# A change to a kernel

A Trainium2 kernel in Tile for eight cores. Each change is traced through the code before it is run; then its result is given, and at the end why.

## The inputs

From the reference program:

~~~python
D_MODEL = 1024
BATCH = 1
SEQ = 2048
DEPTH = 2
DEC_BATCH = 1
DEC_SEQ = 512
PAST_LEN = 128
HEAD_DIM = 64
N_HEADS = D_MODEL // HEAD_DIM
N_KV_HEADS = N_HEADS // 4
GROUP = N_HEADS // N_KV_HEADS
ATTN_WIDTH = N_HEADS * HEAD_DIM
KV_WIDTH = N_KV_HEADS * HEAD_DIM
ATTN_IN_WIDTH = 2 * ATTN_WIDTH + 2 * KV_WIDTH
WINDOW = 128
BLOCK = 128
NUM_BUCKETS = 32
MAX_DISTANCE = 128
N_FGROUPS = 4
FGROUP_CH = D_MODEL // N_FGROUPS
FOURIER_WIDTH = D_MODEL
RMS_EPS = 1e-6
N_MIXERS = 2
N_ATTN_LAYERS = (DEPTH + 1) // 2
N_FOURIER_LAYERS = DEPTH // 2
kernel_name = "hybrid_window_gqa_fnet_encoder"
_drawn_inputs = setup_float32
def setup_float32(seed: int = 0) -> dict:
    key = jax.random.key(0)
    ks = jax.random.split(key, 12)
    f32 = jnp.float32
    return {
        "x_prompt": jax.random.normal(ks[0], (BATCH, SEQ, D_MODEL), f32),
        "x_sample": jax.random.normal(ks[1], (DEC_BATCH, DEC_SEQ, D_MODEL), f32),
        "rel_bias": 0.5 * jax.random.normal(ks[2], (NUM_BUCKETS, N_HEADS), f32),
        "attn_norm": 1.0 + 0.02 * jax.random.normal(ks[3], (N_ATTN_LAYERS, D_MODEL), f32),
        "attn_w_in": jax.random.normal(ks[4], (N_ATTN_LAYERS, D_MODEL, ATTN_IN_WIDTH), f32) * D_MODEL ** -0.5,
        "attn_w_out": jax.random.normal(ks[5], (N_ATTN_LAYERS, ATTN_WIDTH, D_MODEL), f32) * ATTN_WIDTH ** -0.5,
        "attn_sink": 0.5 * jax.random.normal(ks[6], (N_ATTN_LAYERS, N_HEADS), f32),
        "fourier_norm": 1.0 + 0.02 * jax.random.normal(ks[7], (N_FOURIER_LAYERS, D_MODEL), f32),
        "fourier_w_gate": jax.random.normal(ks[8], (N_FOURIER_LAYERS, D_MODEL, FOURIER_WIDTH), f32) * D_MODEL ** -0.5,
        "fourier_w_out": jax.random.normal(ks[9], (N_FOURIER_LAYERS, FOURIER_WIDTH, D_MODEL), f32) * FOURIER_WIDTH ** -0.5,
        "final_norm": 1.0 + 0.02 * jax.random.normal(ks[10], (D_MODEL,), f32),
    }
def setup_float32(seed=0):
    import zlib
    import numpy as np
    out = dict(_drawn_inputs(seed))
    spreads = {}
    factors = {'attn_norm': 8.0, 'attn_sink': 8.0, 'fourier_norm': 36.032, 'final_norm': 8.532}
    for name, (base, spread) in spreads.items():
        noise = np.random.default_rng([zlib.crc32(name.encode()), seed]).standard_normal(out[name].shape)
        drawn = base * np.exp(spread * noise) if base else spread * noise
        out[name] = __import__('jax').numpy.asarray(drawn.astype(out[name].dtype))
    for name, factor in factors.items():
        out[name] = (out[name] * factor).astype(out[name].dtype)
    return out
def setup_inputs():
    return {k: jnp.asarray(v).astype(jnp.bfloat16) for k, v in setup_float32(0).items()}
~~~

## The kernel

This version passes the check below.

~~~python
import functools
import math
from contextlib import ExitStack
import ml_dtypes
import numpy as np
from concourse import bass, mybir
from concourse.kernels.custom_comms.operand import DstId, remote_transfer
from concourse.libnrt import (
    TRN2_NUM_CORES_PER_NODE,
    PhysicalAddress,
    get_dma_mask_from_physical,
    logical_to_physical_core_id,
)
AF = mybir.ActivationFunctionType
ALU = mybir.AluOpType
BF = mybir.dt.bfloat16
F16 = mybir.dt.float16
F32 = mybir.dt.float32
GROUP = [list(range(8))]
BIG = 1e30
def input_shard_spec():
    rows = (None, ("core_a", "core_b", "hbm"), None)
    return {"x_prompt": rows, "x_sample": rows}
@functools.cache
def _physical(node_parity):
    return tuple(logical_to_physical_core_id(lg, node_parity, trn_type="TRN2") for lg in range(TRN2_NUM_CORES_PER_NODE))
@functools.cache
def _route(node_parity, phys, to_rank_of):
    table = _physical(node_parity)
    logical = table.index(phys)
    rank = logical % 8
    dst = table[logical - rank + to_rank_of % 8]
    pa = PhysicalAddress.from_phys(dst)
    return DstId(rid=pa.rid, pnc=pa.pnc), get_dma_mask_from_physical(phys, dst)
def _rank(node_parity, phys):
    return _physical(node_parity).index(phys) % 8
def _some(mask, n, turn):
    bits = [e for e in range(16) if mask >> e & 1]
    bits = bits[-n:] if turn % 2 else bits[:n]
    return sum(1 << e for e in bits)
def _bucket(rel):
    half = 16
    n = -rel
    ret = (n < 0).astype(np.int32) * half
    n = np.abs(n)
    max_exact = half // 2
    large = max_exact + (
        np.log(np.maximum(n, 1) / max_exact) / math.log(128 / max_exact) * (half - max_exact)
    ).astype(np.int32)
    large = np.minimum(large, half - 1)
    return ret + np.where(n < max_exact, n, large)
def _constants():
    c = {}
    rel = np.arange(512) - 127 - 128
    hot = np.zeros((33, 512))
    inside = np.abs(rel) <= 128
    bucket = _bucket(rel)
    hot[bucket[inside], np.nonzero(inside)[0]] = -1.0
    hot[32, ~inside] = BIG
    c["hot"] = hot.astype(ml_dtypes.bfloat16)
    tab = np.zeros((8, 322))
    tab[0, 320] = BIG
    tab[7, 321] = BIG
    for r in range(8):
        pos = 64 * (r - 2) + np.arange(320)
        tab[r, :320][(pos < 0) | (pos >= 512)] = BIG
    c["tab"] = tab.astype(ml_dtypes.bfloat16)
    c["idn"] = np.eye(128).astype(np.float16)
    eye = np.eye(128)
    c["flip"] = (0.5 * np.stack([eye[::-1], np.kron(np.eye(2), np.eye(64)[::-1])], 1)).astype(ml_dtypes.bfloat16)
    ch = np.arange(256)[:, None]
    w = []
    for lo in (0, 64):
        k = np.arange(lo, lo + 65)[None, :]
        w += [np.cos(2 * np.pi * ch * k / 256) * 2, np.sin(2 * np.pi * ch * k / 256) * 2]
    w = np.concatenate(w, 1).reshape(2, 128, 260).transpose(1, 0, 2)
    c["cdft"] = np.ascontiguousarray(w).astype(np.float16)
    def seq(S, parts, nrt):
        r = np.arange(S // 4)[:, None]
        m = np.arange(S // 4)[None, :]
        out = []
        for n1 in range(4):
            th = 2 * np.pi * ((r * (4 * m + n1)) % S) / S
            out += [np.cos(th), -np.sin(th)]
        a = np.stack(out) / math.sqrt(S)
        a = a.reshape(4, 2, nrt, parts, S // 4).transpose(3, 0, 1, 2, 4)
        return np.ascontiguousarray(a).astype(np.float16)
    c["sdp"] = seq(2048, 128, 4)
    c["sds"] = seq(512, 64, 2)
    return c
def kernel(tc, ins, outs):
    nc = tc.nc
    C = {k: nc.inline_tensor(v, name="c_" + k) for k, v in _constants().items()}
    win = ins["attn_w_in"][0].rearrange("(kt p) n -> p kt n", p=128)
    TT = [(0, 128), (1, 128), (2, 64)]
    with ExitStack() as ctx:
        enter = ctx.enter_context
        sb = enter(tc.tile_pool(name="sb", bufs=1))
        wk = enter(tc.tile_pool(name="wk", bufs=5))
        ps = enter(tc.tile_pool(name="ps", bufs=1, space=bass.MemoryType.PSUM))
        E = mybir.EngineType
        enter(tc.manual_schedule(engines={E.PE, E.Activation, E.DVE, E.SP, E.Pool}))
        c1 = ExitStack()
        l1 = c1.enter_context(tc.tile_pool(name="l1", bufs=1))
        NB = {"s": 3, "t": 2, "O": 1, "p": 2}
        rr = [0]
        def psum(shape, dt=F32, tag=None):
            if tag is None:
                tag = "sptspts"[rr[0] % 7]
                rr[0] += 1
            return ps.tile(shape, dt, name="ps_" + tag, tag=tag, bufs=NB[tag])
        def w16(shape, name, dt=BF):
            return wk.tile(shape, dt, name=name, tag="w16")
        def evac(out, in_, eng):
            if eng == "v":
                nc.vector.tensor_copy(out, in_)
            elif eng == "g":
                nc.gpsimd.tensor_copy(out, in_)
            else:
                nc.scalar.copy(out, in_)
        xt = l1.tile([128, 3, 1024], BF, name="xt")
        xp = ins["x_prompt"][0].rearrange("(t p) d -> p t d", p=128)
        idf = sb.tile([128, 128], F16, name="idf")
        gin = l1.tile([8, 128], BF, name="gin")
        gin2 = l1.tile([8, 128], BF, name="gin2")
        wkv = l1.tile([128, 8, 512], BF, name="wkv")
        wrb = l1.tile([33, 16], BF, name="wrb")
        hot = l1.tile([33, 512], BF, name="hot")
        msk = l1.tile([128, 322], BF, name="msk")
        sink = l1.tile([128, 16], BF, name="sink")
        sinks = l1.tile([128, 8], BF, name="sinks")
        flip = l1.tile([128, 2, 128], BF, name="flip")
        cdft = sb.tile([128, 2, 260], F16, name="cdft")
        gfb = sb.tile([128, 1024], BF, name="gfb")
        wq = w16([128, 8, 1024], "wq")
        wg = w16([128, 8, 1024], "wg")
        nc.sync.dma_start(out=xt[:, 0], in_=xp[:, 0])
        nc.scalar.dma_start(out=gin[:], in_=ins["attn_norm"][0].rearrange("(k p) -> k p", p=128))
        nc.gpsimd.dma_start(out=idf[:], in_=C["idn"][:])
        nc.sync.dma_start(out=xt[:, 1], in_=xp[:, 1])
        nc.scalar.dma_start(out=wrb[0:32], in_=ins["rel_bias"][:, :])
        nc.scalar.dma_start(out=hot[:], in_=C["hot"][:])
        nc.sync.dma_start(out=xt[0:64, 2], in_=ins["x_sample"][0])
        nc.sync.dma_start(out=wkv[:, :, 256:512], in_=win[:, :, 1280:1536])
        nc.sync.dma_start(out=wkv[:, :, 0:256], in_=win[:, :, 1024:1280])
        pid = nc.gpsimd.partition_id()
        warm = l1.tile([128, 512], BF, name="warm")
        nc.vector.memset(warm[:], 0.0)
        eps = sb.tile([128, 1], F32, name="eps")
        nc.vector.memset(eps[:], 1024e-6)
        one = sb.tile([128, 2], F32, name="one")
        nc.vector.memset(one[:], 1.0)
        def table(func):
            nc.scalar.activation(one[:, 1:2], one[:, 0:1], func)
        table(AF.Sqrt)
        ones = sb.tile([128, 128], BF, name="ones")
        nc.vector.memset(ones[:], 1.0)
        obank = psum([128, 2, 2, 128], tag="O")
        wp = obank[:, 0].rearrange("p x q -> p (x q)")
        for _ in range(18):
            nc.tensor.matmul(wp, lhsT=warm[:, 0:128], rhs=warm[:, 0:256], start=True, stop=True)
        kl = l1.tile([128, 2, 320], F16, name="kl")
        Vw = l1.tile([128, 4, 256], BF, name="Vw")
        Vs = l1.tile([128, 3, 256], BF, name="Vs")
        vl = l1.tile([128, 768], BF, name="vl")
        kTw = l1.tile([128, 2, 512], F16, name="kTw")
        kTs = l1.tile([128, 2, 5, 64], F16, name="kTs")
        shake = l1.tile([128, 2], F32, name="shake")
        cc_stack = ExitStack()
        cc = cc_stack.enter_context(tc.collective(
            replica_groups=GROUP, shared_outs=[kTw[:], kTs[:], Vw[:], Vs[:], shake[:]], sems=3))
        idb = sb.tile([128, 128], BF, name="idb")
        nc.vector.tensor_copy(idb[:], idf[:])
        nc.vector.memset(wrb[32:33], 1.0)
        gT = sb.tile([128, 16], F32, name="gT")
        gT32 = sb.tile([128, 8], F32, name="gT32")
        gp = psum([128, 16], BF, tag="p")
        nc.tensor.transpose(gp[:, 0:8], gin[:], idb[0:8, 0:8])
        nc.vector.tensor_scalar(gT32[:], gp[:, 0:8], 32.0, None, op0=ALU.mult)
        hT = l1.tile([128, 8, 320], F16, name="hT", tag="hT")
        ss = sb.tile([128, 3], F32, name="ss")
        inv = sb.tile([128, 3], F32, name="inv")
        lined = nc.dram_tensor("lined", [16, 512], BF)
        tps, h0s = [], []
        def normed(t, n):
            sqj = l1.tile([128, 1024], BF, name="sqj", bufs=1)
            h0 = l1.tile([128, 1024], F16, name="h0", bufs=2)
            nc.scalar.activation(sqj[0:n], xt[0:n, t], AF.Square, accum_out=ss[0:n, t:t + 1])
            nc.scalar.activation(inv[0:n, t:t + 1], ss[0:n, t:t + 1], AF.Sqrt, bias=eps[0:n])
            nc.vector.reciprocal(inv[0:n, t:t + 1], inv[0:n, t:t + 1])
            nc.vector.tensor_scalar(h0[0:n], xt[0:n, t], inv[0:n, t:t + 1], None, op0=ALU.mult)
            parts = {}
            for lo, hi, tag in ([(0, 3, "p"), (3, 8, "s")] if t == 1 else [(0, 8, "t")]):
                tp = psum([128, hi - lo, 128], F16, tag=tag)
                for kt in range(lo, hi):
                    nc.tensor.transpose(tp[:, kt - lo, 0:n], h0[0:n, kt * 128:kt * 128 + 128], idf[0:n, 0:n])
                parts[lo, hi] = tp
            tps.append(parts)
        def scaled_act(t, n, lo, hi):
            for kt in range(lo, hi):
                nc.scalar.activation(hT[:, kt, t * 128:t * 128 + n], tps[t][lo, hi][:, kt - lo, 0:n], AF.Copy, scale=gT32[:, kt:kt + 1])
        def scaled(t, n, vec):
            nc.vector.tensor_tensor(hT[:, 0:vec, t * 128:t * 128 + n], tps[t][0, vec][:, :, 0:n],
                                    gT32[:, 0:vec].unsqueeze(2).to_broadcast([128, vec, n]), op=ALU.mult)
        def keep_warm(n):
            for _ in range(2 * n):
                nc.tensor.matmul(wp, lhsT=warm[:, 0:128], rhs=warm[:, 0:256], start=True, stop=True)
        lp = psum([16, 512], tag="s")
        nc.tensor.matmul(lp[:], lhsT=wrb[:], rhs=hot[:], start=True, stop=True)
        keep_warm(4)
        normed(0, 128)
        line = l1.tile([16, 512], BF, name="line")
        nc.vector.tensor_copy(line[:], lp[:])
        nc.sync.dma_start(out=lined[:], in_=line[:])
        nc.sync.dma_start(out=wq[:, :, 0:512], in_=win[:, :, 0:512])
        keep_warm(2)
        normed(1, 128)
        keep_warm(4)
        scaled(0, 128, 8)
        normed(2, 64)
        scaled_act(1, 128, 3, 8)
        scaled(1, 128, 3)
        scaled(2, 64, 8)
        table(AF.Exp)
        nc.gpsimd.dma_start(out=msk[:], in_=C["tab"][bass.ds(pid, 1), :].partition_broadcast(128))
        nc.gpsimd.dma_start(out=sink[:], in_=ins["attn_sink"][0:1, :].partition_broadcast(128))
        sk = ins["attn_sink"][0:1, :].rearrange("o (k x h) -> o k x h", k=2, x=2)
        for x in range(2):
            for k in range(2):
                nc.gpsimd.dma_start(out=sinks[x * 64:(x + 1) * 64, k * 4:k * 4 + 4],
                                    in_=sk[0:1, k, x, :].partition_broadcast(64))
        nc.gpsimd.dma_start(out=flip[:], in_=C["flip"][:])
        nc.gpsimd.dma_start(out=gin2[:], in_=ins["fourier_norm"][0].rearrange("(k p) -> k p", p=128))
        qz = l1.tile([128, 8, 128], F16, name="qz")
        nc.gpsimd.memset(qz[:], 0.0)
        tabp = l1.tile([128, 16, 5, 128], BF, name="tabp")
        def toep(h0, hn, j0, jn, qn):
            base = lined[h0:h0 + hn, :]
            return bass.AP(tensor=base.tensor, offset=base.offset + 128 - qn + j0, ap=[[1, qn], [512, hn], [1, jn]])
        def load_tabp(k):
            nc.sync.dma_start(out=tabp[:, k * 8:k * 8 + 8, 1:4].rearrange("p h c j -> p h (c j)"), in_=toep(k * 8, 8, 0, 384, 128))
        load_tabp(0)
        tabs = l1.tile([128, 8, 320], BF, name="tabs")
        moves = [
            {1: [z for k in range(2) for z in ((kl[:, k, 128:256], kTw[:, k, 0:128]), (kl[:, k, 256:320], kTs[:, k, 1]))],
             -1: [z for k in range(2) for z in ((kl[:, k, 0:128], kTw[:, k, 384:512]), (kl[:, k, 256:320], kTs[:, k, 3]))],
             2: [(kl[:, k, 256:320], kTs[:, k, 0]) for k in range(2)],
             -2: [(kl[:, k, 256:320], kTs[:, k, 4]) for k in range(2)]},
            {1: [(vl[:, 256:512], Vw[:, 0]), (vl[0:64, 512:768], Vs[64:128, 0])],
             -1: [(vl[:, 0:256], Vw[:, 3]), (vl[0:64, 512:768], Vs[64:128, 1])],
             2: [(vl[0:64, 512:768], Vs[0:64, 0])],
             -2: [(vl[0:64, 512:768], Vs[0:64, 2])]},
        ]
        def project_v(t, n, tag, eng):
            p = psum([128, 256], tag=tag)
            for kt in range(8):
                nc.tensor.matmul(p[0:n], lhsT=hT[:, kt, t * 128:t * 128 + n], rhs=wkv[:, kt, 256:512],
                                 start=kt == 0, stop=kt == 7)
            evac(vl[0:n, t * 256:t * 256 + 256], p[0:n], eng)
        project_v(0, 128, "s", "s")
        for kp in range(2):
            p = psum([128, 320], tag="ss"[kp])
            for kt in range(8):
                nc.tensor.matmul(p[:], lhsT=wkv[:, kt, kp * 128:kp * 128 + 128], rhs=hT[:, kt, :],
                                 start=kt == 0, stop=kt == 7)
            evac(kl[:, kp], p[:], "sv"[kp])
        project_v(1, 128, "p", "s")
        project_v(2, 64, "t", "s")
        for arm in tc.SwitchCoreId([E.Pool], n=512):
            par, phys = arm.node_id_4 & 1, arm.pa.phys
            me = _rank(par, phys)
            routes = {d: _route(par, phys, me + d) for d in (1, -1, 2, -2)}
            masks, taken = {}, 0
            for d in sorted(routes, key=lambda d: bin(routes[d][1]).count("1")):
                masks[d] = _some(routes[d][1] & ~taken, 4, 0)
                taken |= masks[d]
            for kind in range(2):
                sends = []
                for d, pieces in moves[kind].items():
                    to = routes[d][0]
                    sends.append(bass.RemoteDMATransfer(
                        dma_engine_mask=masks[d],
                        pieces=[([src], [bass.Dst(dst, rid=to.rid, pnc=to.pnc, write_sem=cc.sems[kind].sem)])
                                for src, dst in pieces]))
                cc.remote_dma_fused(sends)
        nc.gpsimd.memset(wq[0:1, 0, 512:513], 0.0)
        nc.gpsimd.memset(tabp[0:1, 8, 1, 0:1], 0.0)
        cc.wait_inc(cc.sems[0], 16, acquire=[kTw[:], kTs[:]])
        cc.wait_inc(cc.sems[1], 16, acquire=[Vw[:], Vs[:]])
        passed = cc.remote_sem_update_broadcast(cc.sems[2]).ins
        nc.sync.dma_start(out=wq[:, :, 512:1024], in_=win[:, :, 512:1024])
        nc.sync.dma_start(out=wg[:, :, 0:512], in_=win[:, :, 1536:2048])
        load_tabp(1)
        for x in range(2):
            for k in range(2):
                nc.sync.dma_start(out=tabs[x * 64:x * 64 + 64, k * 4:k * 4 + 4], in_=toep(k * 8 + x * 4, 4, 0, 320, 64))
        nc.sync.dma_start(out=wg[:, :, 512:1024], in_=win[:, :, 2048:2560])
        wo = w16([128, 8, 1024], "wo")
        nc.sync.dma_start(out=wo[:], in_=ins["attn_w_out"][0].rearrange("(kt p) n -> p kt n", p=128))
        nsk = l1.tile([128, 16], F32, name="nsk")
        nc.vector.tensor_scalar(nsk[:], sink[:], -1.0, None, op0=ALU.mult)
        nsks = l1.tile([128, 8], F32, name="nsks")
        nc.vector.tensor_scalar(nsks[:], sinks[:], -1.0, None, op0=ALU.mult)
        edge = l1.tile([128, 2], F32, name="edge")
        nc.gpsimd.tensor_copy(Vw[:, 1:3].rearrange("p b n -> p (b n)"), vl[:, 0:512])
        nc.gpsimd.tensor_copy(kTs[:, :, 2], kl[:, :, 256:320])
        nc.gpsimd.tensor_copy(Vs[0:64, 1], vl[0:64, 512:768])
        def finish_tables(k):
            if k == 0:
                nc.vector.tensor_copy(edge[:], msk[:, 320:322])
            tb = tabp[:, k * 8:k * 8 + 8]
            nc.vector.tensor_copy(tb[:, :, 0], tb[:, :, 1])
            nc.vector.tensor_scalar(tb[:, :, 1], tb[:, :, 1], edge[:, 0:1], None, op0=ALU.add)
            nc.vector.tensor_scalar(tb[:, :, 4], tb[:, :, 3], edge[:, 1:2], None, op0=ALU.add)
        sg = l1.tile([128, 8, 320], BF, name="sg")
        def project_gate(i):
            p = psum([128, 320], tag="p")
            for kt in range(8):
                nc.tensor.matmul(p[:], lhsT=wg[:, kt, i * 128:i * 128 + 128], rhs=hT[:, kt, :],
                                 start=kt == 0, stop=kt == 7)
            def act():
                th = l1.tile([128, 320], BF, name="th", bufs=2)
                nc.scalar.activation(th[:], p[:], AF.Tanh, scale=0.5)
                return lambda: nc.vector.scalar_tensor_tensor(sg[:, i], th[:], 1.0, p[:], op0=ALU.add, op1=ALU.mult)
            return act
        qT = l1.tile([128, 8, 256], F16, name="qT")
        def project_q(i):
            kp, h = i // 4, i % 4
            p = psum([128, 320], tag="t" if i < 2 else "p")
            for kt in range(8):
                for x in range(2):
                    hd = kp * 8 + x * 4 + h
                    nc.tensor.matmul(p[x * 64:x * 64 + 64], lhsT=wq[:, kt, hd * 64:hd * 64 + 64], rhs=hT[:, kt, :],
                                     start=kt == 0, stop=kt == 7)
            def act():
                nc.scalar.activation(qT[:, i, :].rearrange("p (b q) -> p b q", b=2),
                                     p[:, 0:256].rearrange("p (b q) -> p b q", b=2)[:, :, ::-1], AF.Copy, scale=-0.125)
                def vec():
                    for x in range(2):
                        nc.vector.tensor_scalar(qz[x * 64:x * 64 + 64, i, x * 64:x * 64 + 64],
                                                p[x * 64:x * 64 + 64, 256:320][:, ::-1], -0.125, None, op0=ALU.mult)
                return vec
            return act
        og_box = []
        class Group:
            pass
        def score(g, k):
            p = psum([128, 384], tag="s")
            g.pr.append(p)
            if g.b < 2:
                i, x = g.kp * 4 + 2 * g.hh + k // 2, k % 2
                rows = slice(x * 64, x * 64 + 64)
                nc.tensor.matmul(p[:], lhsT=qT[rows, i, g.b * 128:g.b * 128 + 128],
                                 rhs=kTw[rows, g.kp, g.b * 128:g.b * 128 + 384], start=True, stop=True)
            else:
                nc.tensor.matmul(p[:, 0:320], lhsT=qz[:, g.kp * 4 + k],
                                 rhs=kTs[:, g.kp].rearrange("p c k -> p (c k)"), start=True, stop=True)
        def start_softmax(g):
            g.pr = []
            g.n = n = 384 if g.b < 2 else 320
            g.s = s = l1.tile([128, 4, 388], F32, name="s", bufs=2)
            g.P = l1.tile([128, 4, 388], BF, name="P", bufs=2)
            g.neg = l1.tile([128, 4], F32, name="neg", bufs=3)
            g.sm = l1.tile([128, 4], F32, name="sm", bufs=3)
            if g.b < 2:
                sc = nsk[:].rearrange("p (k x h) -> p k h x", k=2, x=2)[:, g.kp, 2 * g.hh:2 * g.hh + 2]
                nc.vector.tensor_copy(s[:, :, n:n + 1].rearrange("p (h x) o -> p h (x o)", x=2), sc)
            else:
                nc.vector.tensor_copy(s[:, :, n:n + 1], nsks[:, g.kp * 4:g.kp * 4 + 4].unsqueeze(2))
        def biased(g, k):
            s, neg = g.s, g.neg
            if g.b < 2:
                hd = g.kp * 8 + (k % 2) * 4 + 2 * g.hh + k // 2
                nc.vector.tensor_tensor_reduce(
                    out=s[:, k, 0:384].rearrange("p (c k) -> p c k", k=128),
                    in0=g.pr[k][:].rearrange("p (c k) -> p c k", k=128),
                    in1=tabp[:, hd, 1:4] if g.b == 0 else tabp[:, hd, 0::2], scale=1.0,
                    scalar=nsk[:, hd:hd + 1], op0=ALU.add, op1=ALU.min, accum_out=neg[:, k:k + 1])
            else:
                i = g.kp * 4 + k
                nc.vector.tensor_tensor_reduce(out=s[:, k, 0:320], in0=g.pr[k][:, 0:320], in1=tabs[:, i], scale=1.0,
                                               scalar=nsks[:, i:i + 1], op0=ALU.add, op1=ALU.min,
                                               accum_out=neg[:, k:k + 1])
        def exps(g, k):
            nc.scalar.activation(g.P[:, k, 0:g.n + 1], g.s[:, k, 0:g.n + 1], AF.Exp, bias=g.neg[:, k:k + 1], scale=-1.0,
                                 accum_out=g.sm[:, k:k + 1])
        def spread(g):
            g.D = l1.tile([128, 4, 128], BF, name="D", bufs=2)
            fl = flip[:, 0 if g.b < 2 else 1]
            nc.gpsimd.tensor_tensor(g.D[:], fl.unsqueeze(1).to_broadcast([128, 4, 128]),
                                    g.sm[:].unsqueeze(2).to_broadcast([128, 4, 128]), op=ALU.mult)
        def transposed(g, kb):
            m = 64 if g.b == 2 and kb == 2 else 128
            g.tp[kb] = tp = psum([128, 4, 128], tag="t")
            for k in range(4):
                nc.tensor.matmul(tp[0:m, k], lhsT=g.P[:, k, kb * 128:kb * 128 + m], rhs=g.D[:, k], start=True, stop=True)
        def moved(g, kb, eng):
            m = 64 if g.b == 2 and kb == 2 else 128
            evac(g.PT[0:m, kb], g.tp[kb][0:m], eng)
        def values(g):
            n = 128 if g.b < 2 else 64
            g.o = obank[:, groups.index(g) % 2]
            for x in range(2):
                kv = 2 * g.kp + x
                for kb in range(3):
                    for e in range(2):
                        out = g.o[e * 64:e * 64 + 64, x]
                        if g.b < 2:
                            nc.tensor.matmul(out, lhsT=Vw[:, g.b + kb, kv * 64:kv * 64 + 64], rhs=g.PT[:, kb, 2 * e + x],
                                             start=kb == 0, stop=kb == 2)
                        else:
                            m = 64 if kb == 2 else 128
                            nc.tensor.matmul(out, lhsT=Vs[0:m, kb, kv * 64:kv * 64 + 64],
                                             rhs=g.PT[0:m, kb, e::2, x * 64:x * 64 + 64],
                                             start=kb == 0, stop=kb == 2)
        def gated(g):
            og = og_box[0]
            if g.b < 2:
                cols = slice(g.b * 128, g.b * 128 + 128)
                v = lambda t: t[:, g.kp * 4 + g.hh:g.kp * 4 + g.hh + 3:2, cols]
                nc.vector.tensor_tensor(v(og), g.o, v(sg), op=ALU.mult)
            else:
                v = lambda t: t[:, g.kp * 4:g.kp * 4 + 4, 256:320]
                nc.vector.tensor_tensor(v(og), g.o.rearrange("p x (h q) -> p (x h) q", h=2), v(sg), op=ALU.mult)
        groups = []
        for kp in range(2):
            for b, hh in ((0, 0), (1, 0), (0, 1), (1, 1), (2, 0)):
                g = Group()
                g.b, g.kp, g.hh = b, kp, hh
                groups.append(g)
        for g, after in zip(groups, groups[1:] + [None]):
            g.after = after
        fill = {0: "g0", 1: "g2", 2: "g1 q4", 3: "g3 q5", 4: "q6", 5: "q7 g4", 6: "g6", 7: "g5", 8: "g7"}
        def project(f):
            return (project_q if f[0] == "q" else project_gate)(int(f[1]))
        vec = [project_q(i)() for i in range(3)]
        finish_tables(0)
        nc.vector.tensor_copy(kTw[:, :, 128:384], kl[:, :, 0:256])
        og = l1.tile([128, 8, 320], BF, name="og")
        og_box.append(og)
        def masked_tables(i):
            nc.gpsimd.tensor_tensor(tabs[:, i], tabs[:, i], msk[:, 0:320], op=ALU.add)
        g = groups[0]
        start_softmax(g)
        for k in range(4):
            score(g, k)
            biased(g, k)
            exps(g, k)
        vec.append(project_q(3)())
        for v in vec:
            v()
        pending, ungated = [], []
        for k in range(len(groups) + 1):
            if k == 2:
                finish_tables(1)
            old = groups[k - 1] if k else None
            cur = groups[k] if k < len(groups) else None
            new = cur.after if cur else None
            names = fill.get(k, "").split()
            if cur:
                nc.vector.reciprocal(cur.sm[:], cur.sm[:])
            if old:
                old.tp = {}
                old.PT = l1.tile([128, 3, 4, 128], BF, name="PT", bufs=2)
                transposed(old, 0)
                transposed(old, 1)
                moved(old, 0, "s")
                moved(old, 1, "s")
            if new:
                start_softmax(new)
                for j in range(3):
                    score(new, j)
            if old:
                transposed(old, 2)
            if cur:
                spread(cur)
            a = project(names[0]) if names else None
            for j in range(4):
                if new:
                    if j == 3:
                        score(new, 3)
                    biased(new, j)
                    exps(new, j)
                if j == 1:
                    if old:
                        moved(old, 2, "v")
                    for f in pending:
                        f()
                    pending = []
                    if old:
                        values(old)
                    b = project(names[1]) if len(names) > 1 else None
                    if a:
                        pending.append(a())
            for g in ungated:
                gated(g)
            ungated = [old] if old else []
            if b:
                pending.append(b())
            if k < 4:
                masked_tables(2 * k)
                masked_tables(2 * k + 1)
        for g in ungated:
            gated(g)
        cc.wait_inc(cc.sems[2], passed.remote_sem_inc(), acquire=[shake[:]])
        cc_stack.close()
        gp2 = psum([128, 16], BF, tag="p")
        nc.tensor.transpose(gp2[:, 0:8], gin2[:], idb[0:8, 0:8])
        nc.vector.tensor_copy(gT[:, 8:16], gp2[:, 0:8])
        nc.sync.dma_start(out=cdft[:], in_=C["cdft"][:])
        nc.sync.dma_start(out=gfb[:], in_=ins["final_norm"].rearrange("(o d) -> o d", o=1).partition_broadcast(128))
        wg2 = w16([128, 8, 4, 4, 64], "wg2")
        g2s = ins["fourier_w_gate"][0].rearrange("(kt p) (g x c) -> p kt g x c", p=128, g=4, x=4)
        for kt in range(8):
            nc.sync.dma_start(out=wg2[:, kt, :, 0], in_=g2s[:, kt, :, 0])
            nc.sync.dma_start(out=wg2[:, kt, :, 1], in_=g2s[:, kt, :, 3])
            nc.sync.dma_start(out=wg2[:, kt, :, 2:4], in_=g2s[:, kt, :, 1:3])
        sdpt = [w16([128, 2, 2, 4, 512], "sdp%d" % i, F16) for i in range(2)]
        for i in range(2):
            nc.sync.dma_start(out=sdpt[i][:], in_=C["sdp"][:, i::2])
        wo2 = w16([128, 8, 1024], "wo2")
        o2s = ins["fourier_w_out"][0].rearrange("(g x c) n -> c g x n", g=4, x=4)
        o2d = wo2[:].rearrange("p (g e) n -> p g e n", e=2)
        nc.sync.dma_start(out=o2d[0:64, :, 0], in_=o2s[:, :, 0])
        nc.sync.dma_start(out=o2d[64:128, :, 0], in_=o2s[:, :, 3])
        nc.sync.dma_start(out=o2d[0:64, :, 1], in_=o2s[:, :, 1])
        nc.sync.dma_start(out=o2d[64:128, :, 1], in_=o2s[:, :, 2])
        x1 = sb.tile([128, 8, 320], BF, name="x1")
        xg = sb.tile([128, 8, 320], BF, name="xg")
        table(AF.Sqrt)
        sst = psum([128, 4], tag="t")
        sqa = l1.tile([128, 320], F32, name="sqa")
        sqb = l1.tile([128, 320], BF, name="sqb")
        def sums(mo, sq):
            if mo:
                nc.vector.tensor_tensor(sqb[:] if mo == 7 else sqa[:], sqa[:], sq[:], op=ALU.add)
            else:
                nc.vector.tensor_copy(sqa[:], sq[:])
        prev = None
        for mo in range(8):
            p = psum([128, 320], tag="spp"[mo % 3])
            for kt in range(8):
                nc.tensor.matmul(p[:], lhsT=wo[:, kt, mo * 128:mo * 128 + 128], rhs=og[:, kt, :], start=kt == 0, stop=False)
            for t, n in TT:
                nc.tensor.matmul(p[:, t * 128:t * 128 + n], lhsT=xt[0:n, t, mo * 128:mo * 128 + 128], rhs=idb[0:n, 0:n],
                                 start=False, stop=t == 2)
            sq = l1.tile([128, 320], BF, name="sq", bufs=2)
            nc.scalar.activation(sq[:], p[:], AF.Square)
            nc.scalar.activation(xg[:, mo], p[:], AF.Copy, scale=gT[:, 8 + mo:9 + mo])
            nc.vector.tensor_copy(x1[:, mo], p[:])
            if prev is not None:
                sums(*prev)
            prev = (mo, sq)
        sums(*prev)
        for t, n in TT:
            nc.tensor.matmul(sst[0:n, t:t + 1], lhsT=sqb[:, t * 128:t * 128 + n], rhs=ones[:, 0:1], start=True, stop=True)
        invt = sb.tile([128, 4], F32, name="invt")
        nc.vector.memset(invt[:], 1.0)
        nc.scalar.activation(invt[:, 0:2], sst[:, 0:2], AF.Sqrt, bias=eps[:])
        nc.scalar.activation(invt[0:64, 2:3], sst[0:64, 2:3], AF.Sqrt, bias=eps[0:64])
        nc.vector.reciprocal(invt[:], invt[:])
        table(AF.Silu)
        invd = sb.tile([128, 3, 128], BF, name="invd")
        for t, n in TT:
            nc.vector.tensor_scalar(invd[0:n, t, 0:n], idb[0:n, 0:n], invt[0:n, t:t + 1], None, op0=ALU.mult)
        invB = sb.tile([128, 320], BF, name="invB")
        c1.close()
        l2 = enter(tc.tile_pool(name="l2", bufs=1))
        s1p = l2.tile([128, 8, 2, 130], BF, name="s1p")
        s1s = l2.tile([64, 8, 130], BF, name="s1s")
        for t, n in (TT[2], TT[0], TT[1]):
            for g in range(4):
                p = psum([128, 260])
                for k in range(2):
                    nc.tensor.matmul(p[0:n], lhsT=xg[:, 2 * g + k, t * 128:t * 128 + n], rhs=cdft[:, k],
                                     start=k == 0, stop=k == 1)
                pv = p[0:n].rearrange("p (e f) -> p e f", e=2)
                dst = s1p[:, 2 * g:2 * g + 2, t] if t < 2 else s1s[:, 2 * g:2 * g + 2]
                if g % 2:
                    nc.vector.tensor_scalar(dst, pv, invt[0:n, t:t + 1], None, op0=ALU.mult)
                else:
                    nc.scalar.activation(dst, pv, AF.Copy, scale=invt[0:n, t:t + 1])
        h2 = l2.tile([128, 8, 320], BF, name="h2")
        p = psum([128, 320], tag="t")
        for t, n in TT:
            nc.tensor.matmul(p[:, t * 128:t * 128 + n], lhsT=ones[0:n], rhs=invd[0:n, t, 0:n], start=True, stop=True)
        nc.scalar.copy(invB[:], p[:])
        for kt in range(8):
            nc.vector.tensor_tensor(h2[:, kt], xg[:, kt], invB[:], op=ALU.mult)
        sds = l2.tile([64, 4, 2, 2, 128], F16, name="sds")
        nc.sync.dma_start(out=sds[:], in_=C["sds"][:])
        d1p = l2.tile([128, 8, 2, 130], BF, name="d1p")
        d1s = l2.tile([64, 8, 130], BF, name="d1s")
        with tc.collective(replica_groups=GROUP, shared_outs=[d1p[:], d1s[:]], sems=2) as cc:
            b = cc.remote_dma_broadcast_einops(d1s[:], s1s[:], remote_sem=cc.sems[1], rearrange="R p S f -> S p R f")
            a = cc.remote_dma_broadcast_einops(d1p[:].rearrange("p r t f -> p r (t f)"),
                                               s1p[:].rearrange("p r t f -> p r (t f)"),
                                               remote_sem=cc.sems[0], rearrange="R p S f -> S p R f")
            cc.wait_inc(cc.sems[1], b, acquire=[d1s[:]])
            cc.wait_inc(cc.sems[0], a, acquire=[d1p[:]])
        sg2 = l2.tile([128, 8, 320], BF, name="sg2")
        for R in range(8):
            p = psum([128, 320])
            g, e = R // 2, R % 2
            for kt in range(8):
                nc.tensor.matmul(p[:], lhsT=wg2[:, kt, g, 2 * e:2 * e + 2].rearrange("p x c -> p (x c)"), rhs=h2[:, kt, :],
                                 start=kt == 0, stop=kt == 7)
            nc.scalar.activation(sg2[:, R], p[:], AF.Silu, scale=32.0)
        table(AF.Sqrt)
        def butterflies(d, n, rt, name):
            y = l2.tile([n, 4, rt, 130], BF, name="y" + name)
            nc.vector.tensor_tensor(y[:, 0], d[0], d[2], op=ALU.add)
            nc.vector.tensor_tensor(y[:, 2], d[1], d[3], op=ALU.add)
            nc.vector.tensor_tensor(y[:, 1], d[0], d[2], op=ALU.subtract)
            nc.vector.tensor_tensor(y[:, 3], d[1], d[3], op=ALU.subtract)
            T = l2.tile([n, 4, 2, rt, 128], BF, name="T" + name)
            def a(i, r):
                return y[:, i, :, 64:0:-1] if r else y[:, i, :, 0:64]
            def b(i, r):
                return y[:, i, :, 129:65:-1] if r else y[:, i, :, 65:129]
            def neg(o, u, v):
                nc.vector.scalar_tensor_tensor(o, u, -1.0, v, op0=ALU.mult, op1=ALU.subtract)
            def tt(o, u, v, op):
                nc.vector.tensor_tensor(o, u, v, op=op)
            lo, hi = slice(0, 64), slice(64, 128)
            add, sub = ALU.add, ALU.subtract
            tt(T[:, 0, 0, :, lo], a(0, 0), a(2, 0), add)
            tt(T[:, 0, 0, :, hi], a(0, 1), a(2, 1), add)
            tt(T[:, 0, 1, :, lo], b(0, 0), b(2, 0), add)
            neg(T[:, 0, 1, :, hi], b(0, 1), b(2, 1))
            tt(T[:, 2, 0, :, lo], a(0, 0), a(2, 0), sub)
            tt(T[:, 2, 0, :, hi], a(0, 1), a(2, 1), sub)
            tt(T[:, 2, 1, :, lo], b(0, 0), b(2, 0), sub)
            tt(T[:, 2, 1, :, hi], b(2, 1), b(0, 1), sub)
            tt(T[:, 1, 0, :, lo], a(1, 0), b(3, 0), sub)
            tt(T[:, 1, 0, :, hi], a(1, 1), b(3, 1), add)
            tt(T[:, 1, 1, :, lo], a(3, 0), b(1, 0), add)
            tt(T[:, 1, 1, :, hi], a(3, 1), b(1, 1), sub)
            tt(T[:, 3, 0, :, lo], a(1, 0), b(3, 0), add)
            tt(T[:, 3, 0, :, hi], a(1, 1), b(3, 1), sub)
            tt(T[:, 3, 1, :, lo], b(1, 0), a(3, 0), sub)
            neg(T[:, 3, 1, :, hi], b(1, 1), a(3, 1))
            return T
        def seqdft(T, rt, const_of, M, dst):
            dv = dst[:].rearrange("p j (m f) -> p j m f", f=4)
            for n1 in (0, 2, 1, 3):
                p = psum([128, M])
                for ab in range(2):
                    for r in range(rt):
                        nc.tensor.matmul(p[:], lhsT=T[:, n1, ab, r], rhs=const_of(n1, ab, r),
                                         start=ab == 0 and r == 0, stop=ab == 1 and r == rt - 1)
                evac(dv[:, :, :, n1], p[:].rearrange("p (j m) -> p j m", j=8), "s" if n1 % 2 else "v")
        s2p = l2.tile([128, 8, 256], BF, name="s2p")
        s2s = l2.tile([128, 8, 64], BF, name="s2s")
        d2p = l2.tile([128, 8, 256], BF, name="d2p")
        d2s = l2.tile([128, 8, 64], BF, name="d2s")
        u = l2.tile([128, 8, 320], BF, name="u")
        dqs = d1s[:].rearrange("p (q e) f -> p q e f", q=4)
        Ts = butterflies([dqs[:, q] for q in range(4)], 64, 2, "s")
        seqdft(Ts, 2, lambda n1, ab, r: sds[:, n1, ab, r], 128, s2s)
        with tc.collective(replica_groups=GROUP, shared_outs=[d2s[:]], sems=1) as cc:
            b = cc.remote_dma_broadcast_einops(d2s[:], s2s[:], remote_sem=cc.sems[0], rearrange="R p S f -> S p R f")
            cc.wait_inc(cc.sems[0], b, acquire=[d2s[:]])
        dq = d1p[:].rearrange("p (q r) t f -> p q (r t) f", q=4)
        Tp = butterflies([dq[:, q] for q in range(4)], 128, 4, "p")
        seqdft(Tp, 4, lambda n1, ab, r: sdpt[n1 % 2][:, n1 // 2, ab, r], 512, s2p)
        with tc.collective(replica_groups=GROUP, shared_outs=[d2p[:]], sems=1) as cc:
            a = cc.remote_dma_broadcast_einops(d2p[:], s2p[:], remote_sem=cc.sems[0], rearrange="R p S f -> S p R f")
            cc.wait_inc(cc.sems[0], a, acquire=[d2p[:]])
        fo = l2.tile([128, 3, 1024], BF, name="fo")
        ss2 = l2.tile([128, 3, 2], F32, name="ss2")
        inv2 = l2.tile([128, 3], F32, name="inv2")
        gf32 = l2.tile([128, 1024], BF, name="gf32")
        nc.vector.tensor_scalar(gf32[:], gfb[:], 32.0, None, op0=ALU.mult)
        def final(t, n):
            cols = slice(t * 128, t * 128 + n)
            nc.vector.tensor_tensor(u[:, :, cols], d2s[:] if t == 2 else d2p[:, :, cols], sg2[:, :, cols], op=ALU.mult)
            pp = []
            for hf in range(2):
                p = psum([128, 512])
                for R in range(8):
                    nc.tensor.matmul(p[0:n], lhsT=u[:, R, cols], rhs=wo2[:, R, hf * 512:hf * 512 + 512],
                                     start=R == 0, stop=False)
                for k in range(4):
                    nc.tensor.matmul(p[0:n, k * 128:k * 128 + 128], lhsT=x1[:, hf * 4 + k, cols], rhs=idb[:],
                                     start=False, stop=k == 3)
                sqj = l2.tile([128, 512], BF, name="sqj2", bufs=2)
                nc.scalar.activation(sqj[0:n], p[0:n], AF.Square, accum_out=ss2[0:n, t, hf:hf + 1])
                pp.append(p)
            nc.gpsimd.tensor_tensor(inv2[0:n, t:t + 1], ss2[0:n, t, 0:1], ss2[0:n, t, 1:2], op=ALU.add)
            nc.scalar.activation(inv2[0:n, t:t + 1], inv2[0:n, t:t + 1], AF.Sqrt, bias=eps[0:n])
            nc.vector.reciprocal(inv2[0:n, t:t + 1], inv2[0:n, t:t + 1])
            for hf in range(2):
                nc.vector.scalar_tensor_tensor(fo[0:n, t, hf * 512:hf * 512 + 512], pp[hf][0:n], inv2[0:n, t:t + 1],
                                               gf32[0:n, hf * 512:hf * 512 + 512], op0=ALU.mult, op1=ALU.mult)
        spid = nc.sync.partition_id()
        G = {t: w16([n, 8, 1024], "G%d" % t) for t, n in TT}
        def gather(cc, sem, t, n):
            for arm in tc.SwitchCoreId([mybir.EngineType.Pool], n=512):
                par, phys = arm.node_id_4 & 1, arm.pa.phys
                me = _rank(par, phys)
                to, mask = _route(par, phys, 0)
                cc.remote_dma_fused([
                    remote_transfer(dst_ids=[to], dma_engine_mask=_some(mask, 8, me), remote_sem=sem.sem,
                                    src=fo[0:n, t], dst=G[t][:, me])
                ])
                if me == 0:
                    cc.wait_inc(sem, 64, acquire=[G[t][:]])
            with tc.If(spid == 0):
                if t < 2:
                    nc.sync.dma_start(out=outs[0][0].rearrange("(r t p) d -> t p r d", r=8, t=2)[t], in_=G[t][:])
                else:
                    nc.sync.dma_start(out=outs[1][0].rearrange("(r p) d -> p r d", r=8), in_=G[t][:])
        with tc.collective(replica_groups=GROUP, shared_outs=[G[t][:] for t in range(3)], sems=3) as cc:
            for t, n in (TT[2], TT[0], TT[1]):
                final(t, n)
                gather(cc, cc.sems[t], t, n)
~~~

## The check

Each version is built for the chip and then run in the instruction-level simulator with its race detector on. The run must end, and the outputs must be finite and agree with the reference within bounds. A version can fail by a data race, a semaphore race, a deadlock, NaN or inf, wrong values, a read of memory that it has not written, or a refusal by the build. The simulator fills memory that was never written with NaN and refuses most reads of bytes that still belong to an earlier tile. Tile gives a tile its slot at its first write; tiles of one tag take their slots in the order in which the code first writes them, while other ready work may be reordered; a deadlock over slots is found when the kernel is built. The race detector takes semaphore waits and drains, with what follows from them, as order. Queue order serves between TensorE's matmuls and transposes, except in the row-tile case below; on another engine it does not order a compute instruction's write after an earlier compute instruction's read, whatever the distance. It also counts as data races, when nothing orders them, two engines on one PSUM bank and 32-partition quadrant, reads included; two matmuls from different row tiles of one tiling mode into one bank and quadrant; and two Pool instructions in which different Q7 cores both read or both write the same 16 partitions, the cores being counted from each operand's start partition. A wait on an engine's compute instruction covers its earlier compute instructions. Most reads of SBUF or PSUM bytes last written under another tensor's name are refused, padding included.

## Change 1, to the kernel above

~~~diff
--- before.py
+++ after.py
@@ -430,7 +430,7 @@
                 groups.append(g)
         for g, after in zip(groups, groups[1:] + [None]):
             g.after = after
-        fill = {0: "g0", 1: "g2", 2: "g1 q4", 3: "g3 q5", 4: "q6", 5: "q7 g4", 6: "g6", 7: "g5", 8: "g7"}
+        fill = {0: "g0", 1: "g2", 2: "q4 g1", 3: "q5 g3", 4: "q6", 5: "q7 g4", 6: "g6", 7: "g5", 8: "g7"}
         def project(f):
             return (project_q if f[0] == "q" else project_gate)(int(f[1]))
         vec = [project_q(i)() for i in range(3)]
@@ -447,9 +447,7 @@
             biased(g, k)
             exps(g, k)
         vec.append(project_q(3)())
-        for v in vec:
-            v()
-        pending, ungated = [], []
+        pending, ungated, late = vec, [], []
         for k in range(len(groups) + 1):
             if k == 2:
                 finish_tables(1)
@@ -472,31 +470,30 @@
                     score(new, j)
             if old:
                 transposed(old, 2)
+            pending += [f() for f in late]
             if cur:
                 spread(cur)
-            a = project(names[0]) if names else None
-            for j in range(4):
-                if new:
-                    if j == 3:
-                        score(new, 3)
+            if new:
+                for j in range(2):
                     biased(new, j)
                     exps(new, j)
-                if j == 1:
-                    if old:
-                        moved(old, 2, "v")
-                    for f in pending:
-                        f()
-                    pending = []
-                    if old:
-                        values(old)
-                    b = project(names[1]) if len(names) > 1 else None
-                    if a:
-                        pending.append(a())
+                score(new, 3)
+            a = project(names[0]) if names else None
+            if old:
+                moved(old, 2, "v")
+                values(old)
+            for f in pending:
+                f()
+            b = project(names[1]) if len(names) > 1 else None
+            if new:
+                for j in range(2, 4):
+                    biased(new, j)
+                    exps(new, j)
+            pending = [a()] if a else []
+            late = [b] if b else []
             for g in ungated:
                 gated(g)
             ungated = [old] if old else []
-            if b:
-                pending.append(b())
             if k < 4:
                 masked_tables(2 * k)
                 masked_tables(2 * k + 1)
~~~

### Trace

1. The diff, hunk by hunk.
   - `fill`: k=2 becomes "q4 g1" and k=3 becomes "q5 g3". Touches which projection is `a` or `b`, hence tag "p" order, `qT`, `qz` and `sg`.
   - `for v in vec: v()` goes. The four q closures (DVE reads of PSUM, writes of `qz`) start in `pending`, and a `late` list appears.
   - `pending += [f() for f in late]` issues the ACT half of the previous trip's `b` before `spread`.
   - The j loop is split. Scores 0 to 2 stay where they were, then come biased/exps 0 and 1, score 3, project `a`, `moved(old, 2)`, `values(old)`, pending closures, project `b`, biased/exps 2 and 3.
   - `pending = [a()]` and `late = [b]` replace the old appends, and `gated` now follows them.

2. Do the delayed q closures exhaust tag "p" (2 banks)? Its order of first writes is now q2, q3, g0 (k=0), g2 (k=1), q4, g1 (k=2), q5, g3 (k=3), q6 (k=4), q7, g4 (k=5), g6, g5, g7. At k=0, g0 needs q2's bank, whose last reader is q2's `vec` on DVE, written after `project(names[0])`. So PE waits for DVE. DVE's queue ahead of that closure holds the reciprocal, the `start_softmax` copy, `biased(new, 0)`, `biased(new, 1)` and the closures of q0 and q1. The biased ones need scores 0 and 1, which PE issues before g0. The q closures need matmuls done before the loop. No cycle: DVE reaches q2's closure without g0.

3. Is a slot freed by code written later acceptable at all? In the old k=3, g3 needed the bank of g1, and g1's closure stood in `pending` after `project(names[0])`. The same shape built there, and step 2's dependency graph is acyclic in its own right.

4. Remaining "p" waits.
   - k=1: g2 needs q3's bank, freed in k=0.
   - k=2: q4 needs g0's bank, whose closure ran in k=1. g1 needs g2's, whose closure is in this trip's pending, before `b`.
   - k=3: pending is [q4, g1]. q5 waits for q4's closure. Ahead of it on DVE are biased 0 and 1 and `moved(old, 2, "v")`, fed by `transposed(old, 2)` and scores that PE issues before q5. g3 then waits for g1's closure, which needs g1's tanh. ACT has that tanh after `moved(old, 0/1)` and before exps 0, and g1's matmuls are from k=2. Free.
   - k=4: q6 waits for q5's closure, same shape.
   - k=5: q7 needs g3, closed in k=4. g4 needs q6, closed in this trip before `b`.
   - k=6: g6 waits for q7's closure. k=7: g5 needs g4, closed in k=6. k=8: g7 needs g6, closed in k=7.
   All terminate.

5. Tag "t" (2 banks): q0 and q1 now hold both through k=0. The next "t" write is `transposed(old, 0)` at k=1, since `old` is None at k=0. Their closures are in k=0. `transposed(old, 2)` needs the bank of block 0, freed by the ACT `moved(old, 0, "s")` already issued. Closed.

6. Tag "s" (3 banks): score 3 now precedes `a` and takes the bank of score 0 of the same group, freed by `biased(new, 0)`, which is written before it and needs nothing from score 3. Next trip's scores 0 to 2 need biased 1, 2, 3 of this trip. Biased 2 and 3 now sit on DVE behind the pending closures. Could those closures wait for a later score? They need only p tiles and ACT halves already queued, so no.

7. Are `qT` values written before they are read? Group 5 (kp=1, hh=0) is `new` at k=4 and reads i=4 (scores 0, 1) and i=5 (scores 2, 3). q4 is `a` at k=2 and its ACT write comes from `a()` at the end of k=2. q5 is `a` at k=3, written at the end of k=3. Had q5 stayed second, its write would fall in k=4 after scores 0 to 2; the swap in `fill` prevents that. Group 7 reads i=6, 7 at k=6: q6 is written at the end of k=4, q7 at the end of k=5. Group 2 at k=1 reads i=2, 3, whose ACT halves ran before the loop. Each read follows its write in the code.

8. `qz`: group 4 is `new` at k=3 and reads `qz` 0 to 3, written by DVE in k=0. Group 9 is `new` at k=8 and reads 4 to 7: q4 closes in k=3, q5 in k=4, q6 in k=5, q7 in k=6. The Pool memset precedes all of them, with tracked dependencies.

9. `sg` before `gated`: group m is gated at the end of k=m+2, the last group after the loop. Closures run g0 k=1, g2 k=2, g1 k=3, g3 k=4, g4 k=6, g6 k=7, g5 k=8, g7 k=9. Group 0 needs 0 and 2 at k=2: present, as pending precedes gated. Group 2 needs 1 and 3 at k=4: present. Group 4 needs 0 to 3 at k=6. Group 5 needs 4 and 6 at k=7: present in that trip. Group 7 needs 5 and 7 at k=9: g7's closure runs in that trip, before the gate. No closure is lost: the last `late` entry (g4) is taken at k=6, the last pending at k=9.

10. PSUM collisions. For q, ACT reads `p[:, 0:256]` and DVE reads `p[..., 256:320]` of one bank. The Trainium skill's PSUM page counts even read against read on a bank and quadrant as a collision. Tile serializes such pairs within one tensor, however far apart the halves are written. `obank` holds both halves in one bank: `values(old)` on PE follows the previous trip's `gated` and precedes this trip's, so the tracked order is as before. DVE's gated waits for PE's values, which sits behind `a`; `a` waits only for closures that DVE holds ahead of gated. No loop.

11. Other rotating buffers: `th` (2) is held by at most two gates, as in k=6, where g4 closes before g6's tanh. `P` (2): `exps(new, 0)` needs `transposed(old, 2)`, still earlier. `PT`, `D`, `neg` and `sm` keep their spacing. `masked_tables` at k=0 and 1 precede group 4's use at k=3. No operand changes engine or shape.

12. Weighing: the riskiest new access is g0's matmul into q2's bank at k=0, before q2's closure is written; it closes because `for f in pending: f()` lies on DVE behind work needing only earlier PE instructions. Nothing else stays open, so a pass is forecast.

Verdict before the run: it passes the check (chance of passing: 89 in 100).

### Result

The version passed the check.

## Why change 1 passed

A near version read memory that it had not written, or went out of bounds:

~~~text
concourse.bass_interp.WorkerFailure: Worker process crashed during simulation: 1 (exit code 1), 2 (exit code 1), 3 (exit code 1), 4 (exit code 1), 5 (exit code 1), 6 (exit code 1), 7 (exit code 1), 8 (exit code 1)
Worker 1 raised RuntimeError: Attempt to read data for sbuf tensor qT_1376 (id: 53) accessed memory that's uninitialized
(The other workers' errors are in this exception's `raised`, and on stderr.)
~~~

From that version to this one:

~~~diff
--- before.py
+++ after.py
@@ -431,5 +431,5 @@
         for g, after in zip(groups, groups[1:] + [None]):
             g.after = after
-        fill = {0: "g0", 1: "g2", 2: "g1 q4", 3: "g3 q5", 4: "q6", 5: "q7 g4", 6: "g6", 7: "g5", 8: "g7"}
+        fill = {0: "g0", 1: "g2", 2: "q4 g1", 3: "q5 g3", 4: "q6", 5: "q7 g4", 6: "g6", 7: "g5", 8: "g7"}
         def project(f):
             return (project_q if f[0] == "q" else project_gate)(int(f[1]))
~~~

It holds because every `qT` slice has its ACT half issued before the score that reads it. The easiest break was q5.

In `score`, a group with b < 2, kp=1 and hh=0 reads `i = 4 + k // 2`: scores 0 and 1 use slice 4, scores 2 and 3 use slice 5. The first such group is `groups[5]`, which is `new` at k=4. There scores 0 to 2 are issued first, and only then `pending += [f() for f in late]`.

With `3: "q5 g3"`, q5 is `a`, and `pending = [a()] if a else []` writes `qT[:, 5]` at the end of k=3, a trip before the read.

The near version has `3: "g3 q5"`. There q5 is `b`, goes to `late`, and its write of `qT` is issued in k=4 after score 2. Its run stopped on `qT_1376` as uninitialized. The message names no reader; score 2 of `groups[5]` is likely, since q4 as `b` at k=2 is still written in k=3. The rule comes from the code and the message: a read written ahead of the first write finds unwritten bytes.

The delayed closures do not deadlock tags "p" or "t". DVE reaches each one behind work that needs only PE instructions issued before the waiting matmul. `sg` is in time too, since the closures run before `gated`.

On a chip. No chip run of this version is shown, and a pass in the simulator leaves that open.

The trace in hindsight. Step 7 decided it: "Had q5 stayed second, its write would fall in k=4 after scores 0 to 2" is the near version's fault, and its `qT` message agrees. The recount of tag "p" in step 4, tag "s" in step 6 and the `sg` closures in step 9 matches the code: g5 needs g4's bank, closed in k=6, and g7's closure runs in k=9 before `groups[7]` is gated. Step 12 named g0's matmul into q2's bank as the riskiest access; that wait is real and closes, but the near run shows the `qT` order was the place that breaks. The pass settles the slot waits of steps 2 to 6 and the obank order of step 10 for the build and the simulator.

To carry over. When a software-pipelined loop moves half of a producer into the next trip, find for each deferred write the first trip and the exact instruction that reads it. Here the order of two names in `fill` decides whether `qT` slice 5 is written before score 2 reads it.
